# A change to a kernel

A Trainium2 kernel in raw Bass. Each change is traced through the code before it is run; then its result is given, and at the end why.

## The inputs

From the reference program:

~~~python
D_MODEL = 1024
BATCH = 1
SEQ = 256
DEPTH = 1
NSA_WIDTH = D_MODEL // 2
POOL_WIDTH = D_MODEL // 4
SGU_WIDTH = D_MODEL // 4
MIX_WIDTH = NSA_WIDTH + POOL_WIDTH + SGU_WIDTH
NSA_HEADS = 8
NSA_KV_GROUPS = 2
HEADS_PER_GROUP = NSA_HEADS // NSA_KV_GROUPS
HEAD_DIM = NSA_WIDTH // NSA_HEADS
KV_WIDTH = NSA_KV_GROUPS * HEAD_DIM
GATE_WIDTH = NSA_HEADS * 3
CMP_STRIDE = 16
CMP_LEN = 2 * CMP_STRIDE
CMP_HIDDEN = 2 * HEAD_DIM
SEL_BLOCK = 64
SEL_TOPK = 16
N_LOCAL_SEL = 2
SEL_RATIO = SEL_BLOCK // CMP_STRIDE
SEL_AGG = (1.0, 2.0, 2.0, 2.0, 1.0)
FORCE_SCORE = 1e9
WINDOW = 512
Q_BLOCK = 128
REL_BUCKETS = 32
REL_MAX_DIST = 1024
POOL_WINDOWS = (2, 4, 8, 16)
POOL_GROUPS = len(POOL_WINDOWS)
POOL_CH = POOL_WIDTH // POOL_GROUPS
SGU_GROUPS = 4
SGU_CH = SGU_WIDTH // SGU_GROUPS
SGU_CHUNK = 128
IN_WIDTHS = (NSA_WIDTH, KV_WIDTH, KV_WIDTH, KV_WIDTH, KV_WIDTH, KV_WIDTH, KV_WIDTH,
             GATE_WIDTH, POOL_WIDTH, SGU_WIDTH, SGU_WIDTH)
MEM_LEN = 256
def setup_inputs(seed=0):
    out = dict(first_inputs(seed))
    for name, value in second_inputs(seed + 1).items():
        if name != "x":
            out[name + "_2"] = value
    return out
def setup_inputs(seed=0):
    import zlib
    import numpy as np
    out = dict(_drawn_inputs(seed))
    spreads = {}
    factors = {'cmp_b1': 8.0,
     'cmp_b2': 8.0,
     'sgu_norm_b': 8.0,
     'conv_b': 6.864,
     'mlstm_head_norm_w_2': 7.432}
    for name, (base, spread) in spreads.items():
        noise = np.random.default_rng([zlib.crc32(name.encode()), seed]).standard_normal(out[name].shape)
        drawn = base * np.exp(spread * noise) if base else spread * noise
        out[name] = __import__('jax').numpy.asarray(drawn.astype(out[name].dtype))
    for name, factor in factors.items():
        out[name] = (out[name] * factor).astype(out[name].dtype)
    return out
~~~

## The kernel

This version passes the check below. Parts that the changes do not touch are left out, as marked.

~~~python
from contextlib import ExitStack
import concourse.bass as bass
from concourse import mybir
F32 = mybir.dt.float32
F32R = mybir.dt.float32r
ALU = mybir.AluOpType
ACT = mybir.ActivationFunctionType
AX = mybir.AxisListType
P = 128
S = 256
META = 16
T = META + S
D = 1024
KT = D // P
HEADS, GROUPS, HD = 8, 2, 64
NCMP = 15
CSTRIDE = 16
CMP_FIRST = P // CSTRIDE - 1
FFN_TILES = 22
E_TILES = 16
# ... lines 21 to 24 left out
MASKED = -1.0e30
STRIPS = 4
# ... lines 27 to 33 stand in the diff
CHUNK = {}
NCHUNKS = 0
for _name, _n in _LAYOUT:
    CHUNK[_name] = NCHUNKS
    NCHUNKS += _n
_TILES = dict(sgu_v=1, cmp=1, vsw=1, sgu_mix=1, pool_mix=2, mv=2, mv2=2, down=8, conv_out=8, lout=2)
TILE = {}
_t = 0
for _name, _n in _LAYOUT:
    TILE[_name] = _t
# ... lines 44 to 49 left out
COL = {}
NCOLS = 0
# ... lines 52 to 54 left out
GAINS = COL["pool_scale"]
NORM_X, NORM_MEM, NORM_MIX, NORM_X1, NORM_MEMOUT, NORM_X2, NORM_FFN, NORM_H0, NORM_H1, NORM_FINAL = range(10)
PRE_X, PRE_H1 = range(2)
RAW_X1, RAW_X2, RAW_H0, RAW_H1 = range(4)
ACT_MEM = 4
ACT_FFN = ACT_MEM + MEM_HEADS
ACT_CONV = ACT_FFN + FFN_TILES
# ... lines 62 to 70 stand in the diff
    def __init__(self, eng, sem):
        self.eng, self.sem, self.count = eng, sem, 0
        self.earlier = 0
    def begin_round(self, i, notes):
        self.earlier, self.body_end = notes * i, self.count + notes
    def end_rounds(self, rounds, notes):
        assert self.count == self.body_end
        self.earlier, self.count = 0, self.count + notes * (rounds - 1)
    def note(self, ins):
        ins.then_inc(self.sem, 1)
        self.count += 1
        return ins
    def wait(self):
        self.eng.wait_ge(self.sem, self.count + self.earlier)
# ... lines 85 to 87 left out
def build(nc, weights, x_in, mem_in, meta_in, params, final_gain, rel_bias, onehot, out, bias_rows):
    with ExitStack() as ctx:
        def sb(name, shape, dt=F32):
            return ctx.enter_context(nc.sbuf_tensor(name, shape, dt))
        def sem(name):
            return ctx.enter_context(nc.semaphore(name))
# ... lines 94 to 98 left out
        XR = sb("XR", [P, KT, T])
        XH = sb("XH", [P, KT, T], F32R)
        XL = sb("XL", [P, KT, T], F32R)
        MH = sb("MH", [P, KT, S], F32R)
        ML = sb("ML", [P, KT, S], F32R)
        AH = sb("AH", [P, E_TILES * T], F32R)
        AL = sb("AL", [P, E_TILES * T], F32R)
        cst = sb("cst", [P, NCOLS])
# ... lines 107 to 111 left out
        SQ = sb("SQ", [P, KT, T])
        root = sb("root", [P, T // STRIPS])
        rstd = sb("rstd", [P, T])
        root_m = sb("root_m", [P, T])
        rstd_m = sb("rstd_m", [P, T])
        rb = sb("rb", [33, HEADS])
        sel = sb("sel", [LHEADS, LHEADS, P])
        small = sb("small", [P, 160])
        AR = sb("AR", [P, 12200])
        def col(name, i=0, w=1):
            return cst[:, COL[name] + i:COL[name] + i + w]
        def ar(off, *dims):
            n = 1
            for d in dims:
                n *= d
            v = AR[:, off:off + n]
            if len(dims) == 1:
                return v
            if len(dims) == 2:
                return v.rearrange("p (a b) -> p a b", a=dims[0])
            if len(dims) == 3:
                return v.rearrange("p (a b c) -> p a b c", a=dims[0], b=dims[1])
            return v.rearrange("p (a b c d) -> p a b c d", a=dims[0], b=dims[1], c=dims[2])
        bias = ar(0, HEADS, S)
        Sx = ar(2048, 768)
        PTx = ar(2816, 2, 384)
        RF = ar(2048, 16, 2, 2, 16)
        KC2 = ar(3584, 2, GROUPS, S)
        Pc = ar(3584, 2, 2, 4, 32)
        PcT = ar(4096, GROUPS, S)
        qT = ar(4608, 4, S)
        kT = ar(5632, 2, S)
        Vtok = ar(6144, 2, 2, P)
        VX = ar(6656, GROUPS, 4, HD)
        hc = ar(7168, GROUPS, 4, 32)
        hk = ar(7424, 32)
        kS = ar(10496, 2, S)
# ... lines 149 to 151 left out
        gT = ar(8080, S)
# ... lines 153 to 157 left out
        hot = ar(10496, 512)
# ... lines 159 to 168 left out
        pick = sb("pick", [P, STRIPS])
# ... lines 170 to 174 left out
        uT = sqv[:, 0:512].rearrange("p (a b) -> p a b", a=2)
        vg = sqv[:, 512:1024].rearrange("p (a b) -> p a b", a=2)
        vn = sqv[:, 1024:1536].rearrange("p (a b) -> p a b", a=2)
        yv = Y[:, :, :].rearrange("p a b -> p (a b)")
        pT = yv[:, 0:544].rearrange("p (a b) -> p a b", a=2)
# ... lines 180 to 182 left out
        mem_raw = yv[:, 0:2048].rearrange("p (a b) -> p a b", a=KT)
# ... lines 184 to 217 left out
        gone = ar(7776, T)
# ... lines 219 to 224 stand in the diff
        PTB = psum("turned", 1024)
        OB = [psum("outs0", 512), psum("outs1", 512)]
        def spread(w):
            return OB[0][:, 0:w]
        def spread_mem():
            return PTB[:, 512:512 + S]
        x_loaded = [sem("x_loaded0"), sem("x_loaded1")]
        meta_loaded, mem_loaded, params_loaded, gains_loaded = sem("meta_loaded"), sem("mem_loaded"), sem("params_loaded"), sem("gains_loaded")
# ... lines 233 to 238 stand in the diff
        evacuated = [sem("evacuated0"), sem("evacuated1")]
        consts_ready = sem("consts_ready")
        sgu_masked = sem("sgu_masked")
        sq_ready, stat_ready, root_ready = sem("sq_ready"), sem("stat_ready"), sem("root_ready")
        inverted, rstd_spread = sem("inverted"), sem("rstd_spread")
        mem_sq, last_sq, l_summed, mem_rstd = sem("mem_sq"), sem("last_sq"), sem("l_summed"), sem("mem_rstd")
        raw_hi, raw_lo, squared_rstd, u_tapped = sem("raw_hi"), sem("raw_lo"), sem("squared_rstd"), sem("u_tapped")
        c_conv, c_scaled = sem("c_conv"), sem("c_scaled")
        normed, normed_hi, normed_lo = sem("normed"), sem("normed_hi"), sem("normed_lo")
        mem_normed, mem_hi, mem_lo = sem("mem_normed"), sem("mem_hi"), sem("mem_lo")
        rstd_ready = sem("rstd_ready")
# ... lines 250 to 252 left out
        cmp_in = sem("cmp_in")
        cmp_out, cmp_kv = sem("cmp_out"), sem("cmp_kv")
        pc_zero, hc_zero, vx_zero, sc_masked = sem("pc_zero"), sem("hc_zero"), sem("vx_zero"), sem("sc_masked")
# ... lines 256 to 279 left out
        def acc(t):
            return ACC[t % 2]
# ... lines 282 to 287 left out
        def wait_evacuated(eng, t, i=0):
            eng.wait_ge(evacuated[t % 2], t // 2 + 1 + 2 * i)
        def wait_chunk(eng, n, i=0):
            eng.wait_ge(chunk_done, n + 1 + 4 * i)
        def freed(ins, t):
            ins.then_inc(evacuated[t % 2], 1)
        def wait_y(eng, update):
            eng.wait_ge(y_ready, 7 * update + 7)
            wait_evacuated(eng, TILE[("w_out", "mo", "down")[update]] + KT - 1)
        def a_hi(k, w=S):
            return AH[:, span(k, w)]
# ... lines 299 to 305 stand in the diff
            return lambda k: part[:, (8 + k) * T + lo:(9 + k) * T]
# ... lines 307 to 313 left out
            return a_lo(k) if k < 16 else ML[:, k - 16, :]
# ... lines 315 to 341 stand in the diff
                sp.dma_start(out[b * P:(b + 1) * P, :], final[:, b, :]).then_inc(out_stored, 16)
            sp.wait_ge(out_stored, 32)
        @block.gpsimd
        def _(pool):
            chain = Chain(pool, pool_steps)
            def sum_squares(ready, lo):
                ready(0)
                for m in range(1, KT - 1):
                    ready(m)
                    ins = nc.gpsimd.tensor_tensor(SS[:, lo:T], SQ[:, 0, lo:T] if m == 1 else SS[:, lo:T], SQ[:, m, lo:T], ALU.add)
# ... lines 352 to 372 left out
            nc.gpsimd.memset(hc[:, :, :, :], 0.0).then_inc(hc_zero, 1)
            nc.gpsimd.memset(VX[:, :, :, :], 0.0).then_inc(vx_zero, 1)
            nc.gpsimd.memset(kcmp[:, :, :, :], 0.0).then_inc(kc_zero, 1)
            nc.gpsimd.memset(Sc[:, 0, :, CMP_FIRST:NCMP], MASKED).then_inc(sc_masked, 1)
            pool.wait_ge(params_loaded, 16)
# ... lines 378 to 390 stand in the diff
                if name == "down":
                    def ffn_pool(p, i, hidden, rest):
# ... lines 393 to 423 left out
        def _(act):
            chain = Chain(act, act_steps)
            def hi(n, i=0):
                act.wait_ge(weights_loaded[n % SLOTS], 16 * (n // SLOTS + 1) + 16 * i)
                if n >= SLOTS:
                    act.wait_ge(chunk_done, n - SLOTS + 1 + 4 * i)
                nc.scalar.activation(w_hi[:, n % SLOTS, :], raw[:, n % SLOTS, :], ACT.Copy).then_inc(hi_ready, 1)
            def ahead(n, i=0):
                if n + AHEAD < NCHUNKS:
                    hi(n + AHEAD, i)
            def load_root():
                nc.scalar.activation(small[:, 157:158], eps_col, ACT.Sqrt)
            def take_root(e, w, loaded=False, stat=OB[1]):
                if not loaded:
                    load_root()
                act.wait_ge(stat_ready, e + 1)
                nc.scalar.activation(root[:, 0:w // STRIPS], stat[:, 0:w // STRIPS], ACT.Sqrt, bias=eps_col).then_inc(root_ready, 1)
            def keep_rstd(e, w):
# ... lines 442 to 448 stand in the diff
                    act.wait_ge(x_updated, KT // 2 * u + k // 2 + 1)
                    for j in (k, k + 1):
                        nc.scalar.activation(XH[:, j, lo:T], XR[:, j, lo:T], ACT.Copy, scale=col(gain, j)).then_inc(raw_hi, 1)
                    nc.scalar.activation(SQ[:, k:k + 2, lo:T], XR[:, k:k + 2, lo:T], ACT.Square).then_inc(sq_ready, 2)
                    if fill:
                        fill(k // 2)
            def to_y(t, m, gain, n):
                if m == KT // 2:
                    load_root()
                if m == KT - 1:
                    wait_chunk(act, n)
                    nc.scalar.activation(SQ[:, m, META:T], acc(t)[:, 0:S], ACT.Square).then_inc(last_sq, 1)
                    freed(nc.scalar.activation(Y[:, m, META:T], acc(t)[:, 0:S], ACT.Copy, scale=col(gain, m)), t)
                else:
                    wait_chunk(act, n)
                    nc.scalar.activation(Y[:, m, META:T], acc(t)[:, 0:S], ACT.Copy, scale=col(gain, m)).then_inc(y_ready, 1)
# ... lines 465 to 523 stand in the diff
            def fill_act(h):
# ... lines 525 to 547 stand in the diff
                n = CHUNK["sgu_v"] + 2 * h
                if h < HEADS - 1 and h != GELU_HEAD + 1:
# ... lines 550 to 807 left out
        def _(pe):
# ... lines 809 to 814 left out
            def spread_rstd(e, w, dst=None):
                pe.wait_ge(inverted, e + 1)
                dst = spread(w) if dst is None else dst
                w //= STRIPS
                for r in range(STRIPS):
                    last = nc.tensor.matmul(dst[:, span(r, w)], pick[:, r:r + 1].to_broadcast([P, P]),
                                            root[:, 0:w], start=True, stop=True)
                last.then_inc(rstd_spread, 1)
            def stat_x(e, count, w):
                for k in range(KT):
                    if k % 2 == 0:
                        pe.wait_ge(sq_ready, KT * count + k + 2)
                    last = sum_strips(SQ[:, k, T - w:T], w, k == 0, k == KT - 1)
                last.then_inc(stat_ready, 1)
            def stat_sum(e, count, last_ready, w):
# ... lines 830 to 832 left out
                sum_strips(SQ[:, KT - 1, T - w:T], w, False, True).then_inc(stat_ready, 1)
            def stat_y(e, count):
                stat_sum(e, count, lambda: pe.wait_ge(last_sq, count), S)
            def keep_warm(products):
                for _ in range(products):
# ... lines 838 to 844 stand in the diff
                wh, wl = w_hi[:, s, j * P:(j + 1) * P], w_lo[:, s, j * P:(j + 1) * P]
# ... lines 846 to 857 left out
            def chunk(n, t, xh, xl, w, i=0, k0=0, nk=KT, total=KT, ready=None, order=None, between=None, o=None, depth=2):
                begin(n, t, k0 == 0, i, depth)
                o = acc(t)[:, 0:w] if o is None else o
                order = order or range(k0, k0 + nk)
                for k in order:
                    j = k - k0
                    if between and j == KT // 2:
                        between()
                    if ready:
                        ready(k)
                    last = three(o, n, j, xh(k), xl(k), k0 == 0 and k == order[0], k0 + nk == total and k == order[-1])
                last.then_inc(chunk_done, 1)
# ... lines 870 to 879 stand in the diff
                        cols = slice(k * P, (k + 1) * P)
                        wh, wl = slots(w_hi, n, cols), slots(w_lo, n, cols)
                        nc.tensor.matmul(o, xh(k)[:, b * P:(b + 1) * P], wh, start=(k == 0), stop=False)
                        nc.tensor.matmul(o, xl(k)[:, b * P:(b + 1) * P], wh, start=False, stop=False)
                        last = nc.tensor.matmul(o, xh(k)[:, b * P:(b + 1) * P], wl, start=False, stop=(k == KT - 1))
                last.then_inc(chunk_done, 2)
# ... lines 886 to 893 left out
            def x_ready(k):
                pe.wait_ge(normed_lo, k + 1)
            def h1_ready(k):
                if k % 2 == 0:
                    pe.wait_ge(normed_lo, KT + k // 2 + 1)
                else:
# ... lines 900 to 921 stand in the diff
                o = acc(t)[0:64, 0:S].rearrange("p (r c) -> p r c", r=2)
                for k in range(KT):
                    j, cols = KT * c + k, slice(k * P, (k + 1) * P)
                    rows = slice(2048 + 64 * j, 2048 + 64 * (j + 1))
                    nc.tensor.matmul(o, AH[:, rows], slots(w_hi, n, cols), start=(j == 0), stop=False)
                    nc.tensor.matmul(o, AL[:, rows], slots(w_hi, n, cols), start=False, stop=False)
# ... lines 928 to 940 stand in the diff
                for half in range(2):
                    nc.tensor.matmul(OB[0][half * HD:(half + 1) * HD, g * 16:g * 16 + NCMP], w2[:, 0:HD], hk[:, g * 16:g * 16 + NCMP],
                                     start=True, stop=True)
            for g in range(GROUPS):
# ... lines 945 to 962 stand in the diff
            def sgu_products():
# ... lines 964 to 982 left out
                last.then_inc(pool_mixed, 1)
# ... lines 984 to 991 stand in the diff
                for b in range(2):
                    for c in range(2):
                        rows = slice(c * HD, (c + 1) * HD)
# ... lines 995 to 1266 left out
        def _(dve):
            chain = Chain(dve, vec_steps)
            V = nc.vector
            def lo(n, i=0):
                dve.wait_ge(hi_ready, n + 1 + 4 * i)
                s = n % SLOTS
                V.tensor_tensor(w_lo[:, s, :], raw[:, s, :], w_hi[:, s, :].bitcast(F32), ALU.subtract).then_inc(lo_ready, 1)
            def ahead(n, i=0):
                if n + AHEAD < NCHUNKS:
                    lo(n + AHEAD, i)
            def invert_root(e, w):
                dve.wait_ge(root_ready, e + 1)
                V.reciprocal(root[:, 0:w // STRIPS], root[:, 0:w // STRIPS]).then_inc(inverted, 1)
            def wait_spread(e):
                dve.wait_ge(rstd_spread, e + 1)
            def apply_norm(pre, gain, a, r, h, l, k):
                if k < KT:
                    V.scalar_tensor_tensor(out=SQ[:, k, a:T], in0=XR[:, k, a:T], scalar=col(gain, k), in1=r,
                                           op0=ALU.mult, op1=ALU.mult).then_inc(normed, 1)
                k -= 2
                if k >= 0 and (pre == PRE_X or k % 2 == 0):
                    dve.wait_ge(normed_hi, 8 * pre + k + 1)
                    V.tensor_tensor(l(k), SQ[:, k, a:T], h(k).bitcast(F32), ALU.subtract).then_inc(normed_lo, 1)
# ... lines 1290 to 1314 left out
            def add(k, update, scaled):
                dve.wait_ge(vec_steps, scaled + k // 2 + 1)
                V.tensor_tensor(XR[:, k:k + 2, META:T], XR[:, k:k + 2, META:T], Y[:, k:k + 2, META:T], ALU.add).then_inc(x_updated, 1)
            V.memset(rb[32:33, :], MASKED).then_inc(consts_ready, 1)
# ... lines 1319 to 1341 stand in the diff
            wait_evacuated(dve, TILE["vc"])
# ... lines 1343 to 1382 stand in the diff
                rows = slice(g * HD, (g + 1) * HD)
# ... lines 1384 to 1387 left out
            chain.wait()
            dve.wait_ge(vx_zero, 1)
            for j in range(4):
                last = V.tensor_copy(VX[32 * j:32 * j + 32, :, j, :], vcmp[32 * j:32 * j + 32, :, :])
                if j < 3:
# ... lines 1393 to 1416 stand in the diff
                    chain.note(V.tensor_tensor(Sc[:, b, :, 0:blocks], PTB[:, b * P:(b + 1) * P].rearrange("p (h c) -> p h c", h=HEADS)[:, :, 0:blocks],
                                               bias[:, :, CSTRIDE * (blocks - 1)::-CSTRIDE], ALU.add))
                chain.wait()
# ... lines 1420 to 1442 left out
            def fill_dve(h):
# ... lines 1444 to 1472 left out
                if h == 6:
                    chain.link(V.tensor_tensor(wB[64:128, 1, 15:T], wA[64:128, 1, 15:T], wA[64:128, 1, 7:T - 8], ALU.add))
                    chain.note(V.tensor_tensor(pd[0:64, 1, :], wA[0:64, 1, META:T], inv[0:64, 1, :], ALU.mult))
                    chain.link(V.tensor_tensor(pd[64:128, 1, :], wB[64:128, 1, META:T], inv[64:128, 1, :], ALU.mult))
# ... lines 1477 to 1484 stand in the diff
                        wait_chunk(dve, n)
                        freed(V.tensor_copy(KTm[:, c, :], acc(t)[:, 0:S]), t)
                if h == HEADS - 1:
# ... lines 1488 to 1496 left out
                    for r in range(2):
                        t, rows = TILE["pool_mix"] + r, slice(r * HD, (r + 1) * HD)
                        for j in range(2):
                            last = V.tensor_scalar(t512[rows, j * S:(j + 1) * S], acc(t)[rows, j * S:(j + 1) * S],
                                                   col("pool_scale", j)[rows], None, ALU.mult)
                            if j == 0:
# ... lines 1503 to 1509 stand in the diff
                if h:
# ... lines 1511 to 1809 left out
def _tiles(np, w, cols):
    k = w.shape[0] // P
    return w[:, cols].reshape(k, P, len(cols)).transpose(1, 0, 2).reshape(P, -1)
def _pack_weights(np, a):
    ar = np.arange
    def lin(w):
        return [_tiles(np, w, ar(m * P, (m + 1) * P)) for m in range(w.shape[1] // P)]
    def pad(c):
        return np.concatenate([c, np.zeros((P, D - c.shape[1]), c.dtype)], axis=1)
    def narrow(w, at):
        out = np.zeros((D, P), w.dtype)
        out[:, at] = w
        return _tiles(np, out, ar(P))
    def deep(w):
        rows = [w[r:r + D] for r in range(0, w.shape[0], D)]
# ... lines 1825 to 1829 left out
    q, kc, vc, ks, vs, kw, vw, gt, pin, u, v = np.split(w, np.cumsum([512] + [128] * 6 + [24, 256, 256]), axis=1)
    pairs = [ar(j * P, (j + 1) * P) for j in range(4)]
    keys = [np.concatenate([a[:, g * HD:(g + 1) * HD] for a in (ks, kw)], axis=1) for g in range(GROUPS)]
# ... lines 1833 to 1841 stand in the diff
    up = a["w_up"][0]
# ... lines 1843 to 1850 left out
    lq, lk, lv, lo, lz, lg = np.split(a["mlstm_in_w_2"][0], [1024, 2048, 4096, 6144, 8192], axis=1)
# ... lines 1852 to 1892 left out
    return np.concatenate([f[name] for name, _ in _COLS], axis=1)
# ... lines 1894 to 1922 left out
    bias_rows = nc.dram_tensor("bias_rows", (HEADS, 512), F32, kind="Internal").ap()
# ... lines 1924 to 1926 left out
~~~

## The check

Each version is built for the chip and then run in the instruction-level simulator with its race detector on. The run must end, and the outputs must be finite and agree with the reference within bounds. A version can fail by a data race, a semaphore race, a deadlock, NaN or inf, wrong values, a read of memory that it has not written, or a refusal by the build. The simulator fills memory that was never written with NaN and refuses most reads of bytes that still belong to an earlier tile. The race detector takes semaphore waits and drains, with what follows from them, as order. Queue order serves between TensorE's matmuls and transposes, except in the row-tile case below; on another engine it does not order a compute instruction's write after an earlier compute instruction's read, whatever the distance. It also counts as data races, when nothing orders them, two engines on one PSUM bank and 32-partition quadrant, reads included; two matmuls from different row tiles of one tiling mode into one bank and quadrant; and two Pool instructions in which different Q7 cores both read or both write the same 16 partitions, the cores being counted from each operand's start partition. A wait on an engine's compute instruction covers its earlier compute instructions. Most reads of SBUF or PSUM bytes last written under another tensor's name are refused, padding included.

## Change 1, to the kernel above

~~~diff
--- before.py
+++ after.py
@@ -27,7 +27,7 @@
 STRIP = P // STRIPS
 SLOTS = 4
 AHEAD = SLOTS - 1
-_LAYOUT = [("kc", 1), ("vc", 1), ("vsw", 2), ("ks", 1), ("kw", 1), ("cmp", 4), ("q", 4), ("gates", 1), ("sgu_v", 2), ("sgu_u", 2),
+_LAYOUT = [("kc", 1), ("vc", 1), ("vsw", 2), ("ks", 1), ("kw", 1), ("qa", 1), ("cmp", 4), ("qb", 3), ("gates", 1), ("sgu_v", 2), ("sgu_u", 2),
            ("pool", 2), ("mk", 8), ("sgu_mix", 0), ("pool_mix", 0), ("w_out", 8), ("mv", 4), ("mq", 8), ("mv2", 4),
            ("mo", 8), ("up", 44), ("down", 24), ("conv_in", 64), ("conv_out", 16), ("lgates", 1), ("lk", 8),
            ("lq", 8), ("lv", 16), ("oz", 32), ("lout", 16)]
@@ -62,9 +62,11 @@
 ACT_LSTM = ACT_CONV + E_TILES
 SQ_H1, SQ_FINAL = 32, 40
 WARM, WARM_SPREAD = 4, 10
-WARM_START, WARM_X = 10, 12
+WARM_START = 10
 L_KEYS = ((P, 0, 0), (P, P - META, S), (META, S - META, 2 * S - P + META))
 L_PROBS = 2 * S - P + 2 * META
+def query(j):
+    return (CHUNK["qa"], TILE["qa"]) if j == 0 else (CHUNK["qb"] + j - 1, TILE["qb"] + j - 1)
 def span(k, w):
     return slice(k * w, (k + 1) * w) if isinstance(k, int) else bass.ds(k * w, w)
 class Chain:
@@ -219,6 +221,7 @@
         lf = ar(8048, T)
         negM = root_m[0:LHEADS, :]
         negFM = rstd_m[0:LHEADS, :]
+        rstd_tok = small[:, 62:64]
         acol = small[:, 0:12].rearrange("p (a b) -> p a b", a=3)
         ACC = [psum("acc0", 512), psum("acc1", 512)]
         SC = psum("scores", 1024)
@@ -233,6 +236,9 @@
         rf_zero, sum_ready, cmp_hidden, cmp_copied, rest_pool = (
             sem("rf_zero"), sem("sum_ready"), sem("cmp_hidden"), sem("cmp_copied"), sem("rest_pool"))
         rel_loaded = sem("rel_loaded")
+        token_rstd, shifted, rf_ready, rf_hi, gate_exp, swapped = (
+            sem("token_rstd"), sem("shifted"), sem("rf_ready"), sem("rf_hi"), sem("gate_exp"),
+            sem("swapped"))
         bias_stored, bias_loaded, out_stored = sem("bias_stored"), sem("bias_loaded"), sem("out_stored")
         weights_loaded = [sem(f"weights_loaded{s}") for s in range(SLOTS)]
         hi_ready, lo_ready, chunk_done = sem("hi_ready"), sem("lo_ready"), sem("chunk_done")
@@ -299,7 +305,7 @@
         def a_lo(k, w=S):
             return AL[:, span(k, w)]
         def wait_rstd(eng, e):
-            eng.wait_ge(rstd_ready, (NORM_X1, NORM_X2, NORM_H0, NORM_H1).index(e) + 1)
+            eng.wait_ge(rstd_ready, (NORM_X, NORM_X1, NORM_X2, NORM_H0, NORM_H1).index(e) + 1)
         def raw_parts(lo):
             return (lambda k: XH[:, k, lo:T]), (lambda k: XL[:, k, lo:T])
         def l_in(part, lo):
@@ -315,27 +321,32 @@
         block = ctx.enter_context(nc.Block())
         @block.sync
         def _(sp):
-            sp.dma_start(rb[0:32, :], rel_bias).then_inc(rel_loaded, 16)
-            sp.dma_start(hot[0:33, :], onehot).then_inc(rel_loaded, 16)
-            for c in range(2):
-                sp.dma_start(XR[:, 4 * c:4 * c + 4, META:T], x_in[:, 4 * c:4 * c + 4, :]).then_inc(x_loaded[c], 16)
-            sp.dma_start(cst[:, 0:GAINS], params[:, 0:GAINS]).then_inc(gains_loaded, 16)
             def load(n, i=0):
                 if n >= SLOTS:
                     sp.wait_ge(lo_ready, n - SLOTS + 1 + 4 * i)
                 sp.dma_start(raw[:, n % SLOTS, :], weights[n + 4 * i]).then_inc(weights_loaded[n % SLOTS], 16)
+            def load_x(c):
+                sp.dma_start(XR[:, 4 * c:4 * c + 4, META:T], x_in[:, 4 * c:4 * c + 4, :]).then_inc(x_loaded[c], 16)
             load(0)
+            load_x(0)
+            sp.dma_start(cst[:, 0:GAINS], params[:, 0:GAINS]).then_inc(gains_loaded, 16)
+            load_x(1)
             load(1)
             load(2)
+            load(3)
+            sp.dma_start(rb[0:32, :], rel_bias).then_inc(rel_loaded, 16)
+            sp.dma_start(hot[0:33, :], onehot).then_inc(rel_loaded, 16)
+            load(4)
+            load(5)
+            sp.dma_start(cst[:, GAINS:NCOLS], params[:, GAINS:NCOLS]).then_inc(params_loaded, 16)
             sp.dma_start(mem_raw, mem_in).then_inc(mem_loaded, 16)
-            sp.dma_start(cst[:, GAINS:NCOLS], params[:, GAINS:NCOLS]).then_inc(params_loaded, 16)
-            load(3)
             sp.dma_start(XR[:, :, 0:META], meta_in).then_inc(meta_loaded, 16)
-            rounds = (NCHUNKS - SLOTS) // SLOTS
+            first = SLOTS + 2
+            rounds = (NCHUNKS - first) // SLOTS
             with sp.Fori(0, rounds) as i:
                 for s in range(SLOTS):
-                    load(SLOTS + s, i)
-            for n in range(SLOTS * (rounds + 1), NCHUNKS):
+                    load(first + s, i)
+            for n in range(first + SLOTS * rounds, NCHUNKS):
                 load(n)
             for b in range(2):
                 sp.wait_ge(final_ready[b], 2)
@@ -378,13 +389,16 @@
             sw = col("sgu_w", 0, 512).rearrange("p (h t) -> p h t", h=4)
             nc.gpsimd.affine_select(out=sw, in_=sw, compare_op=ALU.is_ge, fill=0.0, base=0,
                                     pattern=[[0, 4], [1, P]], channel_multiplier=-1).then_inc(sgu_masked, 1)
-            pool.wait_ge(cmp_in, 1)
+            pool.wait_ge(rf_ready, 1)
             nc.gpsimd.memset(AR[:, 3584:4096], 0.0).then_inc(pc_zero, 1)
             pool.wait_ge(bias_copied, 1)
             pool.dma_start(bias_rows, vec[0:HEADS, :]).then_inc(bias_stored, 16)
             pool.wait_ge(bias_stored, 16)
-            pool.dma_start(bias, bass.AP(tensor=bias_rows.tensor, offset=bias_rows.offset + S - 127,
-                                         ap=[[1, P], [512, HEADS], [1, S]])).then_inc(bias_loaded, 16)
+            for j, done in enumerate((CHUNK["qa"], CHUNK["cmp"] + 1, CHUNK["cmp"] + 3, CHUNK["qb"])):
+                wait_chunk(pool, done)
+                pool.dma_start(bias[:, 2 * j:2 * j + 2, :],
+                               bass.AP(tensor=bias_rows.tensor, offset=bias_rows.offset + 2 * j * 512 + S - 127,
+                                       ap=[[1, P], [512, 2], [1, S]])).then_inc(bias_loaded, 16)
             pool.wait_ge(mem_lo, 1)
             nc.gpsimd.memset(pT[:, :, 0:META], 0.0).then_inc(pool_padded, 1)
             for update, name in enumerate(("w_out", "mo", "down")):
@@ -442,7 +456,7 @@
                 act.wait_ge(rstd_spread, e + 1)
                 nc.scalar.activation(rstd[:, T - w:T], spread(w), ACT.Copy).then_inc(rstd_ready, 1)
             def to_hi(pre, lo, dst, k):
-                act.wait_ge(normed, 8 * pre + k + 1)
+                act.wait_ge(normed, k + 1)
                 nc.scalar.activation(dst(k), SQ[:, k, lo:T], ACT.Copy).then_inc(normed_hi, 1)
             def to_hi_and_square(lo, u, gain, fill=None):
                 for k in range(0, KT, 2):
@@ -465,59 +479,66 @@
                     freed(nc.scalar.activation(SQ[:, m, META:T], acc(t)[:, 0:S], ACT.Square), t)
             eps_col = small[:, 158:159]
             act.wait_ge(consts_ready, 8)
-            nc.scalar.activation(small[:, 156:157], eps_col, ACT.Square)
-            for k in range(0, KT, 2):
+            load_root()
+            hi(0)
+            act.wait_ge(gains_loaded, 16)
+            for k in range(KT):
                 if k % 4 == 0:
                     act.wait_ge(x_loaded[k // 4], 16)
-                nc.scalar.activation(SQ[:, k:k + 2, META:T], XR[:, k:k + 2, META:T], ACT.Square).then_inc(sq_ready, 2)
-            hi(0)
-            take_root(NORM_X, S)
+                nc.scalar.activation(XH[:, k, META:T], XR[:, k, META:T], ACT.Copy, scale=col("g_mix_pre", k)).then_inc(normed_hi, 1)
             hi(1)
             hi(2)
-            for k in range(KT):
-                to_hi(PRE_X, META, raw_parts(META)[0], k)
             hi(3)
+            for k in range(0, KT, 2):
+                nc.scalar.activation(SQ[:, k:k + 2, META:T], XR[:, k:k + 2, META:T], ACT.Square).then_inc(sq_ready, 2)
+            hi(4)
+            hi(5)
+            take_root(NORM_X, S, loaded=True)
+            keep_rstd(NORM_X, S)
+            nc.scalar.activation(rstd_tok, OB[0][:, S:S + 2], ACT.Copy).then_inc(token_rstd, 1)
+            def shift(v, name):
+                wait_evacuated(act, TILE[name])
+                for g in range(GROUPS):
+                    nc.scalar.activation(KC2[HD:P, v, g, 0:S - 1], KC2[0:HD, v, g, 1:S], ACT.Copy).then_inc(shifted, 1)
+            shift(0, "kc")
+            hi(6)
+            shift(1, "vc")
+            hi(7)
+            hi(8)
+            act.wait_ge(rf_ready, 1)
+            nc.scalar.activation(AH[:, 2048:3072], RF[:, :, :, :, :].rearrange("p a b c d -> p (a b c d)"), ACT.Copy).then_inc(rf_hi, 1)
             act.wait_ge(bias_vec, 1)
             nc.scalar.activation(vec[0:HEADS, :], PTB[0:HEADS, 512:1024], ACT.Copy).then_inc(bias_copied, 1)
-            n, t = CHUNK["kc"], TILE["kc"]
-            wait_chunk(act, n)
-            for g in range(GROUPS):
-                src = acc(t)[g * HD:(g + 1) * HD, 0:S]
-                chain.note(nc.scalar.activation(KC2[0:HD, 0, g, :], src, ACT.Copy))
-                last = nc.scalar.activation(KC2[HD:P, 0, g, 0:S - 1], src[:, 1:S], ACT.Copy)
-                if g == 0:
-                    chain.note(last)
-            chain.wait()
-            freed(last, t)
-            ahead(CHUNK["vc"])
             act.wait_ge(mem_loaded, 16)
             nc.scalar.activation(KTm[:, :, :], mem_raw, ACT.Square).then_inc(mem_sq, 1)
-            ahead(CHUNK["vsw"])
-            ahead(CHUNK["vsw"] + 1)
-            ahead(CHUNK["ks"])
-            ahead(CHUNK["kw"])
+            hi(9)
+            def swap(j, name):
+                wait_evacuated(act, TILE[name])
+                for a, b in ((0, HD), (HD, 0)):
+                    nc.scalar.activation(kS[a:a + HD, j, :], kT[b:b + HD, j, :], ACT.Copy).then_inc(swapped, 1)
+            hi(10)
             take_root(NORM_MEM, S, loaded=True, stat=PTB)
-            for c in range(4):
+            nc.scalar.activation(small[:, 157:158], eps_col, ACT.Gelu_apprx_tanh)
+            swap(0, "ks")
+            swap(1, "kw")
+            for c in range(1, 4):
                 ahead(CHUNK["cmp"] + c)
-            for j in range(4):
-                n, t = CHUNK["q"] + j, TILE["q"] + j
-                ahead(n)
-                wait_chunk(act, n)
-                freed(nc.scalar.mul(qT[:, j, :], acc(t)[:, 0:S], HD ** -0.5), t)
-                if j == 0:
-                    act.wait_ge(rstd_spread, NORM_MEM + 1)
-                    nc.scalar.activation(rstd_m[:, 0:S], spread_mem(), ACT.Copy).then_inc(mem_rstd, 1)
-                    act.wait_ge(cmp_hidden, 1)
-                    nc.scalar.activation(hk, OB[1][:, 0:32], ACT.Gelu_apprx_tanh, bias=col("cmp_b1", 0)).then_inc(cmp_copied, 1)
-                    act.wait_ge(hc_zero, 1)
-                    for r in range(4):
-                        nc.scalar.activation(hc[:, :, r, 0:NCMP], OB[0][:, 0:32].rearrange("p (g c) -> p g c", g=2)[:, :, 0:NCMP],
-                                             ACT.Gelu_apprx_tanh, bias=col("cmp_b1", 1)).then_inc(cmp_copied, 1)
+            ahead(query(1)[0])
+            act.wait_ge(rstd_spread, NORM_MEM + 1)
+            nc.scalar.activation(rstd_m[:, 0:S], spread_mem(), ACT.Copy).then_inc(mem_rstd, 1)
+            act.wait_ge(cmp_hidden, 1)
+            nc.scalar.activation(hk, OB[1][:, 0:32], ACT.Gelu_apprx_tanh, bias=col("cmp_b1", 0)).then_inc(cmp_copied, 1)
+            act.wait_ge(hc_zero, 1)
+            for r in range(4):
+                nc.scalar.activation(hc[:, :, r, 0:NCMP], OB[0][:, 0:32].rearrange("p (g c) -> p g c", g=2)[:, :, 0:NCMP],
+                                     ACT.Gelu_apprx_tanh, bias=col("cmp_b1", 1)).then_inc(cmp_copied, 1)
+            ahead(query(2)[0])
+            ahead(query(3)[0])
             n, t = CHUNK["gates"], TILE["gates"]
             nc.scalar.activation(small[:, 156:157], eps_col, ACT.Exp)
             ahead(n)
-            wait_chunk(act, n)
-            freed(nc.scalar.activation(gT[0:24, :], acc(t)[0:24, 0:S], ACT.Exp, scale=-1.0), t)
+            wait_evacuated(act, t)
+            nc.scalar.activation(gT[0:24, :], gT[0:24, :], ACT.Exp, scale=-1.0).then_inc(gate_exp, 1)
             def out_hi(j):
                 act.wait_ge(outs, j + 1)
                 nc.scalar.activation(a_hi(j), OB[j % 2][:, 0:S], ACT.Copy).then_inc(act_hi, 1)
@@ -525,23 +546,19 @@
                 if h == 0:
                     t = TILE["sgu_v"]
                     wait_chunk(act, CHUNK["sgu_v"] + 1)
-                    freed(nc.scalar.activation(vg[:, :, :], acc(t)[:, :].rearrange("p (a b) -> p a b", a=2), ACT.Copy), t)
+                    for b in range(2):
+                        last = nc.scalar.activation(vg[:, b, :], acc(t)[:, b * S:(b + 1) * S], ACT.Copy, scale=rstd_tok[:, b:b + 1])
+                        if b == 0:
+                            chain.note(last)
+                    freed(last, t)
                     act.wait_ge(cp_turned, 1)
                     nc.scalar.activation(PcT[:, :, :], OB[0][:, 0:512].rearrange("p (g t) -> p g t", g=2),
                                          ACT.Copy).then_inc(cp_copied, 1)
                 if h == GELU_HEAD:
-                    for j in range(2):
-                        n, t = CHUNK["sgu_u"] + j, TILE["sgu_u"] + j
-                        wait_chunk(act, n)
-                        freed(nc.scalar.activation(uT[:, j, :], acc(t)[:, 0:S], ACT.Copy), t)
                     wait_evacuated(act, TILE["sgu_v"])
+                    chain.wait()
                     nc.scalar.activation(vg[:, :, :], vg[:, :, :], ACT.Gelu_apprx_tanh).then_inc(sgu_gelu, 1)
                 if h == 2:
-                    act.wait_ge(mem_lo, 1)
-                    for j in range(2):
-                        n, t = CHUNK["pool"] + j, TILE["pool"] + j
-                        wait_chunk(act, n)
-                        freed(nc.scalar.activation(pT[:, j, META:T], acc(t)[:, 0:S], ACT.Copy), t)
                     act.wait_ge(sgu_var, 1)
                     nc.scalar.activation(rs2, mv[:, :, 1], ACT.Sqrt, bias=eps_col).then_inc(sgu_root, 1)
             for h in range(HEADS):
@@ -838,7 +855,7 @@
                     nc.tensor.matmul(SC[:, 0:P], ones_d[:, :], ident[:, :], start=True, stop=True)
             def begin(n, t, first, i=0, depth=2):
                 pe.wait_ge(lo_ready, n + 1 + 4 * i)
-                if first and t >= 2:
+                if first and t >= depth:
                     pe.wait_ge(evacuated[t % 2], t // 2 - depth // 2 + 1 + 2 * i)
             def three(o, n, j, h, l, start, stop):
                 s = n % SLOTS
@@ -870,10 +887,12 @@
             def slots(part, n, cols):
                 a, b = sorted((n % SLOTS, (n + 1) % SLOTS))
                 return part[:, a:b + 1:b - a, cols]
-            def pair_tokens(n, t, xh, xl, between=None):
-                begin(n + 1, t, True)
+            def pair_tokens(n, t, xh, xl, between=None, second=None, bank=None, depth=2):
+                begin(n + 1, t, True, depth=depth)
                 for b in range(2):
-                    o = acc(t)[:, b * S:(b + 1) * S].rearrange("p (r c) -> p r c", r=2)
+                    o = (acc(t) if bank is None else bank)[:, b * S:(b + 1) * S].rearrange("p (r c) -> p r c", r=2)
+                    if second and b == 1:
+                        second()
                     for k in range(KT):
                         if between and b == 0 and k == KT // 2:
                             between()
@@ -900,22 +919,25 @@
                     pe.wait_ge(rest_pool, k // 2 + 1)
             pe.wait_ge(consts_ready, 8)
             keep_warm(WARM_START)
-            stat_x(NORM_X, 0, S)
+            def spread_x():
+                pe.wait_ge(inverted, NORM_X + 1)
+                for r in range(STRIPS):
+                    nc.tensor.matmul(OB[0][r % 2 * 64:r % 2 * 64 + 64, S + r // 2:S + r // 2 + 1], root[:, 0:S // STRIPS],
+                                            pick[:, r:r + 1], start=True, stop=True)
+                spread_rstd(NORM_X, S)
+            chunk(CHUNK["kc"], TILE["kc"], xh, xl, S, ready=x_ready)
+            chunk(CHUNK["vc"], TILE["vc"], xh, xl, S)
+            pair_tokens(CHUNK["vsw"], TILE["vsw"], xh, xl, lambda: stat_x(NORM_X, 0, S), spread_x, SC[:, 0:512], depth=4)
+            chunk(CHUNK["ks"], TILE["ks"], xh, xl, S, o=SC[:, 512:512 + S], depth=4)
             pe.wait_ge(rel_loaded, 32)
             nc.tensor.matmul(PTB[0:HEADS, 512:1024], rb[:, :], hot[0:33, :], start=True, stop=True).then_inc(bias_vec, 1)
-            keep_warm(WARM_X)
-            spread_rstd(NORM_X, S)
-            keep_warm(WARM_X)
-            chunk(CHUNK["kc"], TILE["kc"], xh, xl, S, ready=x_ready)
-            chunk(CHUNK["vc"], TILE["vc"], xh, xl, S)
-            pair_tokens(CHUNK["vsw"], TILE["vsw"], xh, xl)
-            chunk(CHUNK["ks"], TILE["ks"], xh, xl, S)
-            chunk(CHUNK["kw"], TILE["kw"], xh, xl, S)
+            chunk(CHUNK["kw"], TILE["kw"], xh, xl, S, depth=4)
+            chunk(*query(0), xh, xl, S, depth=4)
             pe.wait_ge(mem_sq, 1)
             for k in range(KT):
                 last = sum_strips(KTm[:, k, :], S, k == 0, k == KT - 1, PTB)
             last.then_inc(stat_ready, 1)
-            pe.wait_ge(cmp_in, 2)
+            pe.wait_ge(cmp_in, 1)
             for c in range(2):
                 n, t = CHUNK["cmp"] + 2 * c, TILE["cmp"]
                 begin(n + 1, t, c == 0)
@@ -928,13 +950,12 @@
                     last = nc.tensor.matmul(o, AH[:, rows], slots(w_lo, n, cols), start=False, stop=(j == 15))
                 last.then_inc(chunk_done, 2)
             pe.wait_ge(bias_copied, 1)
-            chunk(CHUNK["q"], TILE["q"], xh, xl, S, between=lambda: spread_rstd(NORM_MEM, S, spread_mem()))
+            chunk(*query(1), xh, xl, S, between=lambda: spread_rstd(NORM_MEM, S, spread_mem()))
             wait_evacuated(pe, TILE["cmp"])
             pe.wait_ge(root_ready, 1)
             nc.tensor.transpose(OB[1][:, 0:32], ch[0:32, 0:P], ident[0:32, 0:32])
             nc.tensor.transpose(OB[0][:, 0:32], ch[32:64, P:S], ident[32:64, 32:64]).then_inc(cmp_hidden, 1)
-            for j in range(1, 3):
-                chunk(CHUNK["q"] + j, TILE["q"] + j, xh, xl, S)
+            chunk(*query(2), xh, xl, S)
             w2 = col("cmp_w2", 0, 128)
             pe.wait_ge(cmp_copied, 5)
             for g in range(GROUPS):
@@ -945,18 +966,18 @@
                 last = nc.tensor.matmul(OB[0][:, 64 + g * HD:64 + (g + 1) * HD], hc[:, g, :, :].rearrange("p a b -> p (a b)"),
                                         w2[:, HD:2 * HD], start=True, stop=True)
             last.then_inc(cmp_out, 1)
-            chunk(CHUNK["q"] + 3, TILE["q"] + 3, xh, xl, S)
+            chunk(*query(3), xh, xl, S)
             chunk(CHUNK["gates"], TILE["gates"], xh, xl, S)
             pe.wait_ge(cmp_kv, 2)
             pe.wait_ge(mem_rstd, 1)
             for j in range(4):
-                wait_evacuated(pe, TILE["q"] + j)
+                wait_evacuated(pe, query(j)[1])
                 for b in range(2):
                     o = (b * 4 + j) * 32
                     last = nc.tensor.matmul(PTB[:, o:o + 32], qT[:, j, b * P:(b + 1) * P], kcmp[:, j // 2, :, :].rearrange("p h c -> p (h c)"),
                                             start=True, stop=True)
             last.then_inc(cs_ready, 1)
-            wait_evacuated(pe, TILE["gates"])
+            pe.wait_ge(gate_exp, 1)
             for b in range(2):
                 last = nc.tensor.transpose(OB[1][:, b * 24:(b + 1) * 24], gT[0:24, b * P:(b + 1) * P], ident[0:24, 0:24])
             last.then_inc(gate_turned, 1)
@@ -984,8 +1005,10 @@
             def qk(h):
                 j, r = h // 2, h % 2
                 if h == 0:
+                    wait_evacuated(pe, TILE["vsw"])
                     wait_evacuated(pe, TILE["kw"])
-                    wait_evacuated(pe, TILE["q"] + 3)
+                    wait_evacuated(pe, query(3)[1])
+                    pe.wait_ge(swapped, 4)
                 else:
                     pe.wait_ge(max_ready, h)
                 keys = (kT, kS)[r][:, j // 2, :]
@@ -1319,23 +1342,25 @@
             V.memset(small[:, 158:159], EPS).then_inc(consts_ready, 1)
             lo(0)
             dve.wait_ge(gains_loaded, 16)
+            for k in range(KT):
+                dve.wait_ge(normed_hi, k + 1)
+                V.scalar_tensor_tensor(out=XL[:, k, META:T], in0=XR[:, k, META:T], scalar=col("g_mix_pre", k),
+                                       in1=XH[:, k, META:T].bitcast(F32), op0=ALU.mult, op1=ALU.subtract).then_inc(normed_lo, 1)
+            for n in range(1, 5):
+                lo(n)
             invert_root(NORM_X, S)
-            wait_spread(NORM_X)
-            for k in range(KT + 2):
-                apply_norm(PRE_X, "g_mix_pre", META, spread(S), *raw_parts(META), k)
-            lo(1)
-            lo(2)
-            ahead(CHUNK["kc"])
-            n, t = CHUNK["vc"], TILE["vc"]
-            wait_chunk(dve, n)
-            for g in range(GROUPS):
-                src = acc(t)[g * HD:(g + 1) * HD, 0:S]
-                chain.note(V.tensor_copy(KC2[0:HD, 1, g, :], src))
-                last = V.tensor_copy(KC2[HD:P, 1, g, 0:S - 1], src[:, 1:S])
-                if g == 0:
-                    chain.note(last)
-            freed(last, t)
-            ahead(n)
+            lo(5)
+            wait_rstd(dve, NORM_X)
+            for v, name in enumerate(("kc", "vc")):
+                n, t = CHUNK[name], TILE[name]
+                wait_chunk(dve, n)
+                for g in range(GROUPS):
+                    rows = slice(g * HD, (g + 1) * HD)
+                    last = V.tensor_tensor(KC2[0:HD, v, g, :], acc(t)[rows, 0:S], rstd[rows, META:T], ALU.mult)
+                    if g == 0:
+                        chain.note(last)
+                freed(last, t)
+            lo(6)
             dve.wait_ge(rf_zero, 1)
             dve.wait_ge(params_loaded, 16)
             wait_evacuated(dve, TILE["kc"])
@@ -1343,40 +1368,62 @@
             chain.wait()
             pos = col("cmp_pos", 0, 32).rearrange("p (a b) -> p a b", a=2)
             for v in range(2):
+                dve.wait_ge(shifted, 2 * v + 2)
                 for g in range(GROUPS):
                     src = KC2[:, v, g, :].rearrange("p (c l) -> p l c", l=CSTRIDE)
                     for half in range(2):
                         ks = slice(8 * half, 8 * half + 8)
-                        chain.note(V.tensor_tensor(RF[:, ks, v, g, 0:NCMP], src[:, 0:CSTRIDE:2, half:half + NCMP],
-                                                   pos[:, v, ks].unsqueeze(2).to_broadcast([P, 8, NCMP]), ALU.add))
-            chain.wait()
+                        last = V.tensor_tensor(RF[:, ks, v, g, 0:NCMP], src[:, 0:CSTRIDE:2, half:half + NCMP],
+                                               pos[:, v, ks].unsqueeze(2).to_broadcast([P, 8, NCMP]), ALU.add)
+                        if v + g + half < 3:
+                            chain.note(last)
+            last.then_inc(rf_ready, 1)
+            lo(7)
+            dve.wait_ge(rf_hi, 1)
             rf = RF[:, :, :, :, :].rearrange("p a b c d -> p (a b c d)")
-            V.tensor_copy(AH[:, 2048:3072], rf).then_inc(cmp_in, 1)
-            dve.wait_ge(cmp_in, 1)
             V.tensor_tensor(AL[:, 2048:3072], rf, AH[:, 2048:3072].bitcast(F32), ALU.subtract).then_inc(cmp_in, 1)
-            n, t = CHUNK["vsw"], TILE["vsw"]
-            ahead(n)
-            wait_chunk(dve, n + 1)
-            freed(V.tensor_copy(Vtok[:, :, :, :].rearrange("p r b c -> p b r c"),
-                                acc(t)[:, :].rearrange("p (b r c) -> p b r c", b=2, r=2)), t)
-            ahead(n + 1)
-            for j, name in enumerate(("ks", "kw")):
-                n, t = CHUNK[name], TILE[name]
+            lo(8)
+            def keep_keys(j, name, src):
+                wait_chunk(dve, CHUNK[name])
+                freed(V.tensor_tensor(kT[:, j, :], src[:, 0:S], rstd[:, META:T], ALU.mult), TILE[name])
+            dve.wait_ge(token_rstd, 1)
+            wait_chunk(dve, CHUNK["vsw"] + 1)
+            for b in range(2):
+                last = V.tensor_scalar(Vtok[:, :, b, :], SC[:, b * S:(b + 1) * S].rearrange("p (r c) -> p r c", r=2),
+                                       rstd_tok[:, b:b + 1], None, ALU.mult)
+                if b == 0:
+                    chain.note(last)
+            freed(last, TILE["vsw"])
+            keep_keys(0, "ks", SC[:, 512:1024])
+            keep_keys(1, "kw", acc(TILE["kw"]))
+            lo(9)
+            lo(10)
+            def keep_query(j):
+                n, t = query(j)
                 wait_chunk(dve, n)
-                for a, b in ((0, HD), (HD, 0)):
-                    chain.note(V.tensor_copy(kS[a:a + HD, j, :], acc(t)[b:b + HD, 0:S]))
-                freed(V.tensor_copy(kT[:, j, :], acc(t)[:, 0:S]), t)
-                ahead(n)
+                freed(V.scalar_tensor_tensor(out=qT[:, j, :], in0=acc(t)[:, 0:S], scalar=HD ** -0.5, in1=rstd[:, META:T],
+                                             op0=ALU.mult, op1=ALU.mult), t)
+            keep_query(0)
+            invert_root(NORM_MEM, S)
             n, t = CHUNK["cmp"], TILE["cmp"]
-            ahead(n)
             ahead(n + 1)
             ahead(n + 2)
-            invert_root(NORM_MEM, S)
             wait_chunk(dve, n + 3)
             freed(V.tensor_copy(ch[0:64, :], acc(t)[0:64, 0:S]), t)
             ahead(n + 3)
-            for j in range(2):
-                ahead(CHUNK["q"] + j)
+            def normalise_mem(first, end):
+                for k in range(first, end):
+                    last = V.scalar_tensor_tensor(out=mem_raw[:, k, :], in0=mem_raw[:, k, :], scalar=col("g_mem_kv", k),
+                                                  in1=rstd_m[:, 0:S], op0=ALU.mult, op1=ALU.mult)
+                    if k < KT - 1:
+                        chain.note(last)
+                return last
+            keep_query(1)
+            ahead(query(1)[0])
+            dve.wait_ge(mem_rstd, 1)
+            normalise_mem(0, 3)
+            keep_query(2)
+            ahead(query(2)[0])
             dve.wait_ge(cmp_out, 1)
             dve.wait_ge(kc_zero, 1)
             for g in range(GROUPS):
@@ -1393,24 +1440,20 @@
                     chain.note(last)
             chain.wait()
             last.then_inc(cmp_kv, 2)
-            ahead(CHUNK["q"] + 2)
-            ahead(CHUNK["q"] + 3)
-            dve.wait_ge(mem_rstd, 1)
-            for k in range(KT):
-                last = V.scalar_tensor_tensor(out=mem_raw[:, k, :], in0=mem_raw[:, k, :], scalar=col("g_mem_kv", k),
-                                              in1=rstd_m[:, 0:S], op0=ALU.mult, op1=ALU.mult)
-                if k < KT - 1:
-                    chain.note(last)
-            chain.wait()
-            last.then_inc(mem_normed, 1)
-            ahead(CHUNK["gates"])
+            keep_query(3)
+            ahead(query(3)[0])
+            normalise_mem(3, KT).then_inc(mem_normed, 1)
+            n, t = CHUNK["gates"], TILE["gates"]
+            wait_chunk(dve, n)
+            freed(V.tensor_tensor(gT[0:24, :], acc(t)[0:24, 0:S], rstd[0:24, META:T], ALU.mult), t)
+            ahead(n)
             dve.wait_ge(gate_turned, 1)
             chain.link(V.tensor_scalar(gtok[:, :, :], OB[1][:, 0:48].rearrange("p (a b) -> p a b", a=2), 1.0, None, ALU.add))
             chain.link(V.reciprocal(gtok[:, :, :], gtok[:, :, :]))
             sc = Sc[:, :, :, :].rearrange("p b h c -> p (b h) c")
             def compressed_scores():
                 dve.wait_ge(cs_ready, 1)
-                dve.wait_ge(bias_loaded, 16)
+                dve.wait_ge(bias_loaded, 64)
                 dve.wait_ge(sc_masked, 1)
                 for b in range(2):
                     blocks = CMP_FIRST + b * (P // CSTRIDE)
@@ -1477,8 +1520,19 @@
                     V.tensor_tensor(pd, pd, pT[:, :, META:T], ALU.subtract).then_inc(pool_diff, 1)
             def fill_late(h):
                 if h == 1:
+                    for j in range(2):
+                        n, t = CHUNK["sgu_u"] + j, TILE["sgu_u"] + j
+                        wait_chunk(dve, n)
+                        freed(V.tensor_tensor(uT[:, j, :], acc(t)[:, 0:S], rstd[:, META:T], ALU.mult), t)
                     dve.wait_ge(mem_hi, 1)
                     V.tensor_tensor(ML[:, :, :], mem_raw, MH[:, :, :].bitcast(F32), ALU.subtract).then_inc(mem_lo, 1)
+                if h == 2:
+                    for j in range(2):
+                        n, t = CHUNK["pool"] + j, TILE["pool"] + j
+                        wait_chunk(dve, n)
+                        if j == 0:
+                            dve.wait_ge(mem_lo, 1)
+                        freed(V.tensor_tensor(pT[:, j, META:T], acc(t)[:, 0:S], rstd[:, META:T], ALU.mult), t)
                 if 3 <= h < HEADS - 1:
                     for c in range(2 * (h - 3), 2 * (h - 3) + 2):
                         n, t = CHUNK["mk"] + c, TILE["mk"] + c
@@ -1503,7 +1557,7 @@
                                 chain.note(last)
                         chain.wait()
                         freed(last, t)
-            dve.wait_ge(bias_loaded, 16)
+            dve.wait_ge(bias_loaded, 64)
             for h in range(HEADS):
                 n = CHUNK["sgu_v"] + 2 * h
                 dve.wait_ge(scores, h + 1)
@@ -1833,9 +1887,9 @@
     def pairs_of(name, tiles):
         return [tiles[m ^ 1 if (CHUNK[name] + m - m % 2) % SLOTS == SLOTS - 1 else m] for m in range(len(tiles))]
     parts = lin(kc) + lin(vc) + lin(vs) + lin(vw) + lin(keys[0]) + lin(keys[1])
-    for r in (0, D):
-        parts += [_tiles(np, a["cmp_w1"][0, kv].reshape(2048, P)[r:r + D], ar(P)) for kv in range(2)]
-    parts += [_tiles(np, q, p) for p in pairs] + [narrow(gt, ar(24))] + pairs_of("sgu_v", lin(v)) + lin(u) + lin(pin)
+    hidden = [_tiles(np, a["cmp_w1"][0, kv].reshape(2048, P)[r:r + D], ar(P)) for r in (0, D) for kv in range(2)]
+    queries = [_tiles(np, q, p) for p in pairs]
+    parts += queries[0:1] + pairs_of("cmp", hidden) + queries[1:4] + [narrow(gt, ar(24))] + pairs_of("sgu_v", lin(v)) + lin(u) + lin(pin)
     mv = lin(a["w_mv"][0])
     parts += lin(a["w_mk"][0]) + lin(a["w_out"][0]) + pairs_of("mv", mv[0:4]) + lin(a["w_mq"][0]) + pairs_of("mv2", mv[4:8])
     parts += lin(a["w_mo"][0])
~~~

### Trace

1. Hunks in order.
 - `_LAYOUT`: `q` is split into `qa` and `qb` around `cmp`.
 - `query(j)`, `rstd_tok = small[:, 62:64]` and six semaphores are added.
 - `wait_rstd` gains NORM_X.
 - SP loads are reordered and the loop starts at 6.
 - Pool: memset gated by `rf_ready`, bias DMA in four pieces.
 - ACT: raw `XH`, `shift`, `swap`, `rf_hi`, in-place gate exp, scaled `vg`.
 - PE: `begin` depth, vsw and ks in SC, `spread_x`, stat inside vsw.
 - DVE: raw `XL`, multiplication by `rstd` at evacuation, `uT` and `pT`.
 - Packing follows the new order.

2. Numbering. Chunks: kc 0, vc 1, vsw 2-3, ks 4, kw 5, qa 6, cmp 7-10, qb 11-13, gates 14, sgu_v 15-16, sgu_u 17-18, pool 19-20, mk from 21. Tiles: kc 0, vc 1, vsw 2, ks 3, kw 4, qa 5, cmp 6, qb 7-9, gates 10, sgu_v 11, taking one tile per chunk for `qa` and `qb` (the lookup line is left out). Totals and everything from gates on keep their numbers.

3. Is the cmp weight order right at chunk 7? Slots are 3 and 0, and `slots` sorts them to 0, 3. `pairs_of("cmp", hidden)` swaps when 7 % 4 == 3, so chunk 8 (slot 0) holds hidden[0] and chunk 7 (slot 3) holds hidden[1]. Pair 9-10 uses slots 1, 2 with no swap. Values agree.

4. PSUM reuse. `begin` waits `evacuated[t % 2]` for `t // 2 - depth // 2 + 1`.
 - vsw (t=2, depth 4) and ks (t=3, depth 4) wait for nothing. They write SC banks 0 and 1, touched before only by `keep_warm` on PE.
 - kw (t=4) waits evacuated[0] >= 1, which is kc, the last user of ACC[0]. qa (t=5) waits evacuated[1] >= 1, vc.
 - cmp (t=6, depth 2) waits >= 3, kw. Tile 7 waits evacuated[1] >= 3, qa.
 - DVE frees kc, vc, vsw, ks, kw, qa, cmp, q1, q2, q3, gates in that order, so no increment can stand for another.
 - `qk(0)` reuses SC. It waits for vsw and kw; ks is earlier on DVE than kw. Covered.

5. `spread_x`: stationary `root[:, 0:64]`, moving `pick[:, r:r+1]`, output 64 partitions at 0 or 64 in columns S and S+1 of OB[0]. Token 64r+m lands at partition 64(r%2)+m, column r//2, which is the token layout of `vg` and `Vtok`. Could the following `start=True` matmuls destroy it? The Trainium skill's PSUM page says first_mm clears bits and not data, and nothing accumulates afterwards. ACT reads only after `rstd_spread`, carried by the last matmul. PE's next OB[0] write follows cmp's evacuation, which follows DVE's `token_rstd` wait, so ACT's reads precede it.

6. Deadlock around the first statistic. PE's vsw needs lo_ready 4 and squares; ACT squares after `hi(3)`. `hi(4)` needs chunk_done 1 and `hi(5)` needs 2; kc and vc need only lo(0), lo(1) and `normed_lo`. `take_root` then meets stat_ready from inside vsw. DVE runs lo(1..4), then `invert_root`; PE resumes in `second`. SP's load(4) and load(5) need lo_ready 1 and 2. It moves.

7. Middle stretch. hi(6) needs chunk_done 3 (vsw), hi(7) 4, hi(8) 5 (ks, whose lo(4) is done). DVE's RF needs `shifted` 2 and 4: ACT issues shift 0 before hi(6) and shift 1 before hi(7). `rf_hi` follows hi(8). kw needs lo(5); hi(9) needs kw; hi(10) needs qa, with lo(6) done. `mem_sq` precedes hi(9), and PE asks for it after qa. cmp needs lo(8) and lo(10), both issued before `keep_query(0)`. Then hi and lo 11, 12, 13, 14, 15, 16, 17 each occur once on both engines. No cycle.

8. KC2. DVE writes rows 0:64; ACT waits for evacuation and copies shifted columns into 64:128. Column 255 of the upper half stays unwritten: RF reads at most token 16*15+14 = 254. Pool's memset of AR 3584:4096 waits `rf_ready`, on DVE's last KC2 read, and DVE had waited for ACT's shifts. RF columns from `rf_zero` reach ACT through `rf_ready`. AH and AL reach PE through `cmp_in` 1, issued after `rf_hi`.

9. `kS` shares AR 10496:11008 with `hot`. PE's `bias_vec` matmul reads `hot`; ACT waits `bias_vec` before `swap`. `swapped` 4 guards `qk(0)`.

10. Bias DMAs: gates at chunk_done 7, 9, 11, 12, all reached without the bias. Offset 2j*512+129 and shape [128, 2, 256] tile the old transfer. Both readers wait for 64, the full sum, so a partial count cannot pass.

11. Counters. `normed` now starts in PRE_H1, so `to_hi` waits k+1; `normed_hi` still got eight, so `8 * pre` in `apply_norm` stands; `normed_lo` likewise. `rstd_ready` gets one extra increment and the list one extra entry. Pool's part of the H1 normalisation is left out.

12. Mem. `normalise_mem(0, 3)` follows `mem_rstd`, after ACT's Square of `mem_raw`. The removed `chain.wait()` before `mem_normed` is no loss: a wait on the last product covers earlier DVE ones.

13. Gates: DVE writes `gT` scaled, ACT applies exp(-x) after evacuation, PE waits `gate_exp`. Exact in value.

14. Heads. `fill_late(1)` waits chunks 17, 18 and `fill_late(2)` 19, 20: the pattern 15+2h of the existing mk lines at h=3 (21, 22). Tile 13 still waits for ACT's release of tile 11, so evacuated[1] stays ordered. `pT` overlays `mem_raw`; DVE waits `mem_lo` first. `vg` products are both finished before the Gelu by `chain.wait()` and evacuation. The DVE reader of `uT` and the first DVE reader of `pT` are left out, so their waits cannot be traced.

15. SP loop: first=6, s=0 gives load(6), waiting lo_ready 3; the tail begins at 6+4*rounds. No index is skipped.

16. Operands: each DVE product has one PSUM input and one SBUF input; ACT takes a [P,1] scale. For KC2 both inputs start on the same partition. Raw x times gain split hi/lo, then multiplied by 1/rms, is the same linear map. Other users of `small[:, 62:64]` are not visible.

17. The riskiest new access is vsw and ks in SC without an evacuation wait, closed by `wait_evacuated(pe, TILE["vsw"])` with the kw wait in `qk(0)`. No printed line yields a fault; what remains is unseen readers of `uT`, `pT` and `small`. The forecast is a pass.

Verdict before the run: it passes the check (chance of passing: 77 in 100).

### Result

The version passed the check. It also gave the right result on a Trainium2 chip.

## Why change 1 passed

A near version failed with a data race:

~~~text
PsumBankConflict: PSUM bank conflict (core 0): Activation READ(outs0) and the earlier PE WRITE(outs0) both use PSUM bank 6, partitions 0-31, and nothing orders them: the earlier instruction is PE instruction #121 and engine Activation is only synchronized with PE instructions through #118.
Prior Instruction I-1936 :  PE Matmult out=[dt.float32@outs0_set+257:[[512, 64], [1, 1]]] in=[dt.float32@pick_set+2:[[4, 128], [1, 1]], dt.float32@root_set:[[68, 128], [1, 64]]] start_tensor_calc=True stop_tensor_calc=True tile_size=(128, 64) tile_position=(0, 0) 
[cut]
~~~

From that version to this one:

~~~diff
--- before.py
+++ after.py
@@ -237,7 +237,7 @@
             sem("rf_zero"), sem("sum_ready"), sem("cmp_hidden"), sem("cmp_copied"), sem("rest_pool"))
         rel_loaded = sem("rel_loaded")
-        token_rstd, shifted, rf_ready, rf_hi, gate_exp, swapped, token_turned = (
+        token_rstd, shifted, rf_ready, rf_hi, gate_exp, swapped = (
             sem("token_rstd"), sem("shifted"), sem("rf_ready"), sem("rf_hi"), sem("gate_exp"),
-            sem("swapped"), sem("token_turned"))
+            sem("swapped"))
         bias_stored, bias_loaded, out_stored = sem("bias_stored"), sem("bias_loaded"), sem("out_stored")
         weights_loaded = [sem(f"weights_loaded{s}") for s in range(SLOTS)]
@@ -496,5 +496,4 @@
             take_root(NORM_X, S, loaded=True)
             keep_rstd(NORM_X, S)
-            act.wait_ge(token_turned, 1)
             nc.scalar.activation(rstd_tok, OB[0][:, S:S + 2], ACT.Copy).then_inc(token_rstd, 1)
             def shift(v, name):
@@ -922,9 +921,9 @@
             keep_warm(WARM_START)
             def spread_x():
+                pe.wait_ge(inverted, NORM_X + 1)
+                for r in range(STRIPS):
+                    nc.tensor.matmul(OB[0][r % 2 * 64:r % 2 * 64 + 64, S + r // 2:S + r // 2 + 1], root[:, 0:S // STRIPS],
+                                            pick[:, r:r + 1], start=True, stop=True)
                 spread_rstd(NORM_X, S)
-                for r in range(STRIPS):
-                    last = nc.tensor.matmul(OB[0][r % 2 * 64:r % 2 * 64 + 64, S + r // 2:S + r // 2 + 1], root[:, 0:S // STRIPS],
-                                            pick[:, r:r + 1], start=True, stop=True)
-                last.then_inc(token_turned, 1)
             chunk(CHUNK["kc"], TILE["kc"], xh, xl, S, ready=x_ready)
             chunk(CHUNK["vc"], TILE["vc"], xh, xl, S)
~~~

The easiest place to break is bank OB[0], which holds both the row spread of 1/rms (columns 0 to S-1) and the per-token copy (columns S, S+1). In `spread_x` the four token matmuls come first and `spread_rstd(NORM_X, S)` last. Its `last.then_inc(rstd_spread, 1)` therefore follows all of `spread_x`'s writes to the bank, and a wait on it covers earlier PE instructions. ACT's wait in `keep_rstd` orders both its reads, `spread(w)` and `OB[0][:, S:S + 2]`.

The near version issued the token matmuls after `spread_rstd`. ACT was released at PE #118, likely the last spread matmul. The named write is #121: `outs0` column 257, `pick` offset 2, tile position (0, 0). That is r = 2, since S + 1 = 257 and 2 % 2 = 0. The read is likely `keep_rstd`'s: the later `rstd_tok` read waited for `token_turned`. That wait came after the first read, and the different columns did not help.

The deciding rule is in the message (one bank and quadrant, reads included). The Trainium skill's PSUM page agrees: TensorE writes and ScalarE reads on one bank and quadrant collide even at disjoint columns. The near version on a chip: not run. The passing version was right on the chip.

The trace in hindsight. The forecast was right. Step 5 decided it: `rstd_spread` is "carried by the last matmul" and ACT reads only after it, which is the order that the near version lacked. Step 17 chose the SC reuse as riskiest; the near run points to OB[0] instead. One false step, 16: "each DVE product has one PSUM input and one SBUF input"; the `XL` product reads `XR` and `XH`, and `normalise_mem` reads `mem_raw` and `rstd_m`, all SBUF. Steps 2, 11, 14 and 16 left matters open on left-out lines; the pass settles the readers of `uT` and `pT` and the use of `small[:, 62:64]` for this run.

To carry over. When two matmul results share one PSUM bank and quadrant, check that the increment releasing the first reader on another engine sits on the last matmul into that bank or on a later TensorE compute instruction or drain, that the later matmul waits for that reader, or that other waits or drains order the two, even if the columns differ.
